# A change to a kernel

A Trainium2 kernel in raw Bass. Each change is traced through the code before it is run; then its result is given, and at the end why.

## The inputs

From the reference program:

~~~python
D_MODEL = 1024
BATCH = 1
SEQ = 256
DEPTH = 1
N_MIXERS = 2
RMS_EPS = 1e-6
GN_EPS = 1e-6
NEG_INF = -1e30
NSA_HEADS = 16
NSA_HEAD_DIM = 64
NSA_KV_GROUPS = 4
NSA_Q_PER_GROUP = NSA_HEADS // NSA_KV_GROUPS
NSA_WIDTH = NSA_HEADS * NSA_HEAD_DIM
NSA_KV_WIDTH = NSA_KV_GROUPS * NSA_HEAD_DIM
CMP_BLOCK = 32
CMP_STRIDE = 16
CMP_HIDDEN = 256
SLC_BLOCK = 64
SLC_TOPN = 16
SLC_Q_BLOCK = 32
WIN_SIZE = 512
WIN_Q_BLOCK = 128
FORCED_SCORE = 1e3
NSA_PROJ = NSA_WIDTH + 6 * NSA_KV_WIDTH + 3 * NSA_HEADS + 3 * NSA_WIDTH
REL_BUCKETS = 32
REL_MAX_DIST = 128
RET_HEADS = 4
RET_QK_DIM = 256
RET_V_DIM = 512
RET_QK_WIDTH = RET_HEADS * RET_QK_DIM
RET_WIDTH = RET_HEADS * RET_V_DIM
RET_CHUNK = 128
ROPE_BASE = 10000.0
RET_PROJ = 2 * RET_QK_WIDTH + 2 * RET_WIDTH
DEPTH_2 = 2
D_MIX = D_MODEL
SB_WIDTH = D_MIX // 2
CONV_WIDTH = D_MIX - SB_WIDTH
SB_HEAD_DIM = 64
SB_HEADS = SB_WIDTH // SB_HEAD_DIM
CONV_K = 3
Q_BLOCK = 128
D_FF = 7 * D_MODEL // 2
N_EXPERTS = 8
TOP_K = 2
def setup_inputs(seed=0):
    out = dict(first_inputs(seed))
    for name, value in second_inputs(seed + 1).items():
        if name != "x":
            out[name + "_2"] = value
    return out
def setup_inputs(seed=0):
    import zlib
    import numpy as np
    out = dict(_drawn_inputs(seed))
    spreads = {}
    factors = {'q_norm_g_2': 5.585,
     'k_norm_g_2': 4.736,
     'conv_b_2': 3.216,
     'attn_out_g_2': 2.892,
     'ple_norm_g_2': 81.075,
     'conv_out_g_2': 3.533,
     'ffn_norm_g_2': 4.069}
    for name, (base, spread) in spreads.items():
        noise = np.random.default_rng([zlib.crc32(name.encode()), seed]).standard_normal(out[name].shape)
        drawn = base * np.exp(spread * noise) if base else spread * noise
        out[name] = __import__('jax').numpy.asarray(drawn.astype(out[name].dtype))
    for name, factor in factors.items():
        out[name] = (out[name] * factor).astype(out[name].dtype)
    return out
~~~

## The kernel

This version passes the check below. Parts that the changes do not touch are left out, as marked.

~~~python
from contextlib import ExitStack
import numpy as np
import concourse.bass as bass
from concourse import mybir
F32 = mybir.dt.float32
F32R = mybir.dt.float32r
I32 = mybir.dt.int32
U32 = mybir.dt.uint32
ALU = mybir.AluOpType
ACT = mybir.ActivationFunctionType
AX = mybir.AxisListType.X
P = 128
S = 256
NT = S // P
D = 1024
KD = D // P
NB = 512
KU = 4
NH, DH, NG = 16, 64, 4
# ... lines 20 to 30 left out
NFB = FF // NB
NE = 8
EPS = 1e-6
RAW = 6
SPL = 3
AHEAD = SPL - 1
UNITS_ROUND = 2 * NFB * 2 + FF // (KU * P) * 2
# ... lines 38 to 50 left out
    def block(m, c0, n=NB, kt=KD):
        return [(m, k, min(KU, kt - k), c0, n) for k in range(0, kt, KU)]
# ... lines 53 to 76 left out
    before = nsa + mix(0) + ffn("dense_w1_2", "dense_w3_2", "dense_w2_2") + ple(0) + mix(1)
    return before, ffn("moe_w1_2", "moe_w3_2", "moe_w2_2"), ple(1)
def first_unit_of():
    at, out = 0, {}
# ... lines 81 to 87 left out
def build(nc, t, out):
    U = first_unit_of()
    B = {}
# ... lines 91 to 94 left out
        B[name] = nblk
# ... lines 96 to 107 left out
    before, per_round, after = weight_units()
    assert len(before) == U["ffn1"] and len(per_round) == UNITS_ROUND
    with ExitStack() as ctx:
        def sb(name, shape, dt=F32, scope=ctx):
            return scope.enter_context(nc.sbuf_tensor(name, shape, dt))
        def fill(name, used, scope=ctx):
            used = -(-used // 32) * 32
            if used % LINE:
                sb(name, [P, (LINE - used % LINE) // 4], scope=scope)
        fill("front", FRONT)
        raw = sb("raw", [P, RAW, KU * NB])
        whi = sb("whi", [P, SPL, KU * NB], F32R)
        wlo = sb("wlo", [P, SPL, KU * NB], F32R)
        h = sb("h", [P, NT, D])
        tok = sb("tok", [P, NT, D])
        xh = sb("xh", [P, KD, S], F32R)
        xl = sb("xl", [P, KD, S], F32R)
        con = sb("con", [P, SMALL_WORDS])
        fill("con_end", 4 * SMALL_WORDS)
# ... lines 127 to 133 stand in the diff
        ogain = part("ogain").rearrange("p (i k) -> p i k", k=KD)
# ... lines 135 to 145 stand in the diff
                XW = 2 * (CB // 2) * NG * NC_
                XT = XW + P - NG * NC_
                xw = sb("xw", [P, XT], scope=a)
            bias = sb("bias", [P, NH, S], scope=nsa)
# ... lines 150 to 202 left out
        with ExitStack() as ff:
# ... lines 204 to 206 left out
            with ExitStack() as a:
                hTh = sb("hTh", [P, FF // P, S], F32R, scope=a)
                hTl = sb("hTl", [P, FF // P, S], F32R, scope=a)
                zeros = sb("zeros", [P, D], scope=a)
# ... lines 211 to 227 stand in the diff
                ends = sb("ends", [P, 2, NT], scope=a)
                rowi = sb("rowi", [P, 2, NT], U32, scope=a)
# ... lines 230 to 235 stand in the diff
            with ExitStack() as a:
                ptTh = sb("ptTh", [P, 2, S], F32R, scope=a)
# ... lines 238 to 240 left out
        ps = ctx.enter_context(nc.psum_tensor("ps", [P, 8, NB], F32))
# ... lines 242 to 245 left out
        def sem(name, each_round=0):
            per[name] = each_round
            return ctx.enter_context(nc.semaphore(name))
        unit_loaded = [sem(f"unit_loaded{s}", 16 * UNITS_ROUND // RAW) for s in range(RAW)]
        high_done, low_done, half_used = (sem(n, 2 * UNITS_ROUND) for n in ("high_done", "low_done", "half_used"))
        banks_free = [sem(f"banks_free{i}", BLOCKS_ROUND // 2) for i in range(2)]
        hidden_turned, hidden_high, hidden_low = (
            sem(n, NFB) for n in ("hidden_turned", "hidden_high", "hidden_low"))
        act_step, dve_step = sem("act_step"), sem("dve_step")
        gate_made = sem("gate_made")
        hidden_made = sem("hidden_made")
        pick_done = sem("pick_done")
        zeros_set = sem("zeros_set")
        rows_cleared = sem("rows_cleared")
        rows_ready = sem("rows_ready")
# ... lines 261 to 263 left out
        last_stored = [sem(f"last_stored{half}") for half in range(2)]
# ... lines 265 to 273 stand in the diff
        h_turned = sem("h_turned")
# ... lines 275 to 295 left out
        logit_shift = sem("logit_shift")
        root_done = sem("root_done")
        factor_done = sem("factor_done")
# ... lines 299 to 303 left out
        xh_done = sem("xh_done")
# ... lines 305 to 328 left out
        ln_done = sem("ln_done")
# ... lines 330 to 337 stand in the diff
        slots_counted = sem("slots_counted")
        h_normed = sem("h_normed")
# ... lines 340 to 343 left out
        xl_done = sem("xl_done")
# ... lines 345 to 356 left out
        mix_squares = sem("mix_squares")
# ... lines 358 to 365 stand in the diff
            def at(self, semaphore, n):
                k = per[semaphore.name]
                return n if self.r is None or not k else self.r * k + n
# ... lines 369 to 371 left out
            def freed(self, b):
                count = len([x for x in range(b % 2, b + 1, 2) if x not in z_blocks])
                return self.at(banks_free[b % 2], count)
        def pair(b):
            return 2 * (b % 2)
        dense_diag, dense_cols = tok[:, 0, 0:S], tok[:, 0, S:2 * S]
        def turned_place(k, j):
            if k == 3:
                bank = 4 + j // KU + 2 * (j % KU // 2)
            else:
                bank = 4 + j // 2
# ... lines 383 to 388 stand in the diff
            return st[:, 8 + T:9 + T]
        def unit_columns(v, post):
            if (v >= U["ffn1"]) != post:
                return KU * NB if v >= U["o1"] else before[v][2] * before[v][4]
            _, _, nk, _, n = after[v - U["ffn1"]] if post else before[v]
# ... lines 394 to 398 left out
        def _(sp):
# ... lines 400 to 416 left out
            def store(half, n, semaphore):
                sp.wait_ge(y_copied, g.at(y_copied, 2))
                sp.dma_start(y_dram[half][bass.ds(n, 1)].rearrange("a p n -> p (a n)"),
                             yo[:, half * NB:(half + 1) * NB]).then_inc(semaphore, 16)
            def round_loads(r, e):
                g.r = r
                for j, unit in enumerate(per_round):
                    load(U["ffn1"] + j, unit, e)
                    if j == NFB:
                        for half in range(2):
# ... lines 427 to 433 stand in the diff
                round_loads(r, r)
            g.r = None
            sp.wait_ge(rounds_known, 1)
            rounds = sp.value_load(nround[0:1, 0:1], min_val=NE, max_val=2 * NE)
# ... lines 438 to 453 left out
        def _(pool):
# ... lines 455 to 469 left out
            for i in range(2):
                pool.wait_ge(mixl_done, 2 * i + 2)
                small(p_loaded, pt_in[:], t["pt"][i])
                if i == 0:
# ... lines 474 to 476 left out
                    pool.dma_start(tokens_dram.rearrange("a p d -> p a d"),
                                   zeros[:].unsqueeze(1).broadcast_to([P, 2 * NE + 1, D])).then_inc(rows_cleared, 16)
                    for half in range(2):
# ... lines 480 to 485 stand in the diff
                for k in range(2):
                    pool.indirect_dma_start(tokens_dram.rearrange("a p d -> (a p) d"),
                                            bass.IndirectOffsetOnAxis(ap=rowi[:, k, T:T + 1], axis=0),
                                            tok[:, T, :], None).then_inc(dispatched, 16)
# ... lines 490 to 498 left out
        def _(act):
            g = Prog()
            def step(ins):
                g.n += 1
                ins.then_inc(act_step, 1)
                act.wait_ge(act_step, g.n)
            AC = nc.scalar.activation
            def split_to(u):
                while g.split <= u:
                    v = g.split
                    n = unit_columns(v, g.post)
                    act.wait_ge(unit_loaded[v % RAW], g.at(unit_loaded[v % RAW], 16 * (v // RAW + 1)))
                    for half in range(2):
                        if v >= SPL:
                            last = half if unit_columns(v - SPL, g.post) == n else 1
                            act.wait_ge(half_used, g.at(half_used, 2 * (v - SPL) + last + 1))
                        c = slice(half * n // 2, (half + 1) * n // 2)
                        AC(whi[:, v % SPL, c], raw[:, v % RAW, c], ACT.Copy).then_inc(high_done, 1)
                    g.split += 1
            def root(k):
# ... lines 519 to 522 left out
                AC(st[:, 2:4], st[:, 0:2], ACT.Sqrt, scale=1.0 / D, bias=epst[:, 0:1])\
                    .then_inc(root_done, 1)
            def turned_high(k, half):
                act.wait_ge(h_turned, 2 * k + half - 1)
# ... lines 527 to 532 stand in the diff
                split_to(u + 1)
                turned_high(k, 1)
                root(k)
# ... lines 536 to 664 left out
                def turn(f):
                    act.wait_ge(hidden_turned, g.at(hidden_turned, f + 1))
                    AC(mTh[:, f * KU:(f + 1) * KU, :], ps[:, 6 + f % 2, :].rearrange("p (k n) -> p k n", k=KU),
                       ACT.Copy).then_inc(hidden_high, 1)
# ... lines 669 to 682 left out
            def mix(i):
# ... lines 684 to 737 left out
                for j in range(2):
                    ins = AC(xh[:, mix_tile(2 + j), :].rearrange("p (t n) -> p t n", t=NT), pv_place(j), ACT.Copy,
                             scale=ogain[:, i, 2 + j:3 + j])
# ... lines 741 to 746 left out
            def ple(i):
                ub, bb = U[f"ple{i}"], B[f"ple{i}"]
                start(3 * i + 3, ub)
                for j in range(2):
# ... lines 751 to 753 left out
                    if j == 0:
                        act.wait_ge(p_loaded, 16 * (i + 1))
                        AC(ptTh[:], pt_in[:], ACT.Copy).then_inc(ph_done, 1)
                split_to(ub + 5)
            act.wait_ge(con_loaded, 16)
            mix(0)
# ... lines 760 to 778 stand in the diff
            with act.Fori(0, rounds) as r:
                g.r = r
                expert(lambda: split_gathered(1))
                for half in range(2):
                    act.wait_ge(rows_stored[half], g.at(rows_stored[half], 16))
                for half in range(2):
                    act.wait_ge(half_used, g.at(half_used, 2 * (U["ffn1"] + UNITS_ROUND - 1 + half)))
                    AC(yo[:, half * NB:(half + 1) * NB], ps[:, 4 + half, :], ACT.Copy).then_inc(y_copied, 1)
# ... lines 787 to 792 left out
        def _(dve):
            g = Prog()
            def step(ins):
                g.n += 1
                ins.then_inc(dve_step, 1)
                dve.wait_ge(dve_step, g.n)
            V = nc.vector
            def split_to(u):
                while g.split <= u:
                    v = g.split
                    n = unit_columns(v, g.post)
                    for half in range(2):
                        dve.wait_ge(high_done, g.at(high_done, 2 * v + half + 1))
                        c = slice(half * n // 2, (half + 1) * n // 2)
                        V.tensor_tensor(wlo[:, v % SPL, c], raw[:, v % RAW, c], whi[:, v % SPL, c].bitcast(F32),
                                        ALU.subtract).then_inc(low_done, 1)
                    g.split += 1
            def invert_root(k):
# ... lines 811 to 822 stand in the diff
                    ins = V.scalar_tensor_tensor(out=xl[:, j, :], in0=xt[:, j, :], scalar=gains[:, 0, j:j + 1],
                                                 in1=xh[:, j, :].bitcast(F32), op0=ALU.mult, op1=ALU.subtract)
                ins.then_inc(xl_done, 1)
# ... lines 826 to 1038 left out
                def turn(f):
                    dve.wait_ge(hidden_high, g.at(hidden_high, NFB + f + 1))
                    k = slice(f * KU, (f + 1) * KU)
                    V.tensor_tensor(mTl[:, k, :], ps[:, 6 + f % 2, :].rearrange("p (k n) -> p k n", k=KU),
                                    mTh[:, k, :].bitcast(F32), ALU.subtract).then_inc(hidden_low, 1)
# ... lines 1044 to 1063 left out
            def mix(i):
# ... lines 1065 to 1146 left out
                def add_part(b):
                    j = (b - B[f"o{i}"]) % 2
                    dve.wait_ge(half_used, g.through(b))
                    for T in range(NT):
                        c = slice(j * NB, (j + 1) * NB)
# ... lines 1152 to 1157 stand in the diff
                dve.wait_ge(mix_sums, 2 * i + 1)
                V.tensor_copy(st[:, 24:26], ps[:, pair(B[f"o{i}"] + 1), 0:NT]).then_inc(conv_sums_copied, 1)
# ... lines 1160 to 1170 left out
                k, nu = 3 * i + 2, U[f"ffn{i}"]
                dve.wait_ge(mix_root, 2 * i + 2)
# ... lines 1173 to 1182 stand in the diff
                turned_low(3 * i + 3, 0)
                split_to(ub + 1)
                turned_low(3 * i + 3, 1)
# ... lines 1186 to 1189 left out
                V.tensor_tensor(ptTl[:], pt_in[:], ptTh[:].bitcast(F32), ALU.subtract).then_inc(pl_done, 1)
                for j in range(2):
                    split_to(min(ub + 2 * j + 1 + AHEAD, ub + 5))
                for j in range(2):
# ... lines 1194 to 1202 left out
                    dve.wait_ge(banks_free[b % 2], g.freed(b))
                    c = slice(j * NB, (j + 1) * NB)
                    V.tensor_tensor(h[:, :, c], h[:, :, c], pm[:], ALU.add).then_inc(h_half, 1)
                dve.wait_ge(h_half, 2 * i + 2)
            mix(0)
            split_to(U["ffn0"] + 2)
            invert_root(2)
# ... lines 1210 to 1304 stand in the diff
                expert(lambda: split_gathered(1))
            g.r = rounds
            for half in range(2):
                c = slice(half * NB, (half + 1) * NB)
# ... lines 1309 to 1321 left out
        def _(pe):
            g = Prog()
            mm = nc.tensor.matmul
            def turn(dst, src, idn=None):
                return nc.tensor.transpose(dst, src, ident if idn is None else idn)
# ... lines 1327 to 1348 left out
            def block(u, b, hi, lo, kt=KD, n=NB, nt=NT, units=None, norm=None, between=None):
                bank = pair(b)
                outs = [ps[:, bank + T, 0:n] for T in range(nt)]
                start_block(b)
                ku = units or KU
# ... lines 1354 to 1360 stand in the diff
                             (lambda: turn_rows(norm, 1)) if norm and i == 0 else None)
            def start_block(b):
                back = b - 2 if b - 2 not in z_blocks else B["z"] - (2 if (b - B["z"]) % 2 == 0 else 1)
                if back >= 0:
                    pe.wait_ge(banks_free[back % 2], g.freed(back))
# ... lines 1366 to 1371 left out
            def turn_rows(k, half):
                if k == 1:
# ... lines 1374 to 1389 stand in the diff
                .then_inc(tab_product, 1)
# ... lines 1391 to 1396 left out
            X = (tile_of(xh), tile_of(xl))
# ... lines 1398 to 1542 left out
            def unit_T(u, b, v, norm=None):
# ... lines 1544 to 1550 stand in the diff
                        turn_rows(norm, 1)
                    ks = range(half * KU // 2, (half + 1) * KU // 2)
                    pe.wait_ge(high_done, g.at(high_done, 2 * u + half + 1))
# ... lines 1554 to 1568 left out
            def dense():
                ub, bb = U["ffn0"], B["ffn0"]
# ... lines 1571 to 1586 left out
            def expert(x, hx, extra):
                ub, bb = U["ffn1"], B["ffn1"]
                def turn_hidden(f):
                    pe.wait_ge(banks_free[(bb + 2 * f + 1) % 2], g.freed(bb + 2 * f + 1))
                    if f >= 2:
                        pe.wait_ge(hidden_low, g.at(hidden_low, NFB + f - 1))
# ... lines 1593 to 1600 stand in the diff
                u, nk = ub + 4 * NFB, FF // P
                for k0 in range(0, nk, KU):
                    if k0 == 0:
                        pe.wait_ge(hidden_low, g.at(hidden_low, 2 * NFB - 1))
                        pe.wait_ge(y_copied, g.at(y_copied, 2))
# ... lines 1606 to 1614 left out
            def mix(i):
# ... lines 1616 to 1641 left out
                def stick(hb):
                    pe.wait_ge(sp_done, 2 * i + hb + 1)
                    for a in range(4):
                        for o, w_, x in (((0, S), ntri, (0, S)), ((S, S + P), ntri, (S, S + P)),
                                         ((P, S), nones, (S, S + P)), ):
                            mm(ps[:, 4 + a, o[0]:o[1]], w_, spb[:, a, x[0]:x[1]], start=False, stop=False,
                               skip_group_check=True)
                        for c in (0, S):
                            ins = mm(ps[:, 4 + a, c:c + P], ident, negm, start=False, stop=c == S,
                                     skip_group_check=True)
# ... lines 1652 to 1663 left out
                def sums(bank, j0):
                    for T in range(NT):
                        for j in range(j0, j0 + KU):
# ... lines 1667 to 1677 stand in the diff
                scores(0)
# ... lines 1679 to 1693 left out
                pe.wait_ge(mix_squares, 2 * i + 2)
# ... lines 1695 to 1702 stand in the diff
                    turn_rows(6, 0)
                block(ub, bb, *X, norm=3 * i + 3)
                block(ub + 2, bb + 1, *X)
                pe.wait_ge(pl_done, i + 1)
                for j in range(2):
                    block(ub + 4 + j, bb + 2 + j, tile_of(ptTh), tile_of(ptTl), kt=2)
            mix(0)
# ... lines 1710 to 1750 stand in the diff
            M = (lambda k, T: mTh[:, k, :], lambda k, T: mTl[:, k, :])
            with pe.Fori(0, rounds) as r:
                g.r = r
                pe.wait_ge(gather_low, g.at(gather_low, 1))
# ... lines 1755 to 1767 left out
def square_constants():
# ... lines 1769 to 1775 stand in the diff
    square = np.concatenate([np.asarray(x, np.float32) for x in parts], axis=1)
    return square, np.asarray(tril, np.float32), np.asarray(diag, np.float32)
# ... lines 1778 to 1793 left out
    before, per_round, after = weight_units()
# ... lines 1795 to 1811 left out
    square, tril, diag = square_constants()
# ... lines 1813 to 1831 left out
    return np.ascontiguousarray(np.concatenate(list(parts.values()), axis=1), np.float32)
# ... lines 1833 to 1864 left out
~~~

## The check

Each version is built for the chip and then run in the instruction-level simulator with its race detector on. The run must end, and the outputs must be finite and agree with the reference within bounds. A version can fail by a data race, a semaphore race, a deadlock, NaN or inf, wrong values, a read of memory that it has not written, or a refusal by the build. The simulator fills memory that was never written with NaN and refuses most reads of bytes that still belong to an earlier tile. The race detector takes semaphore waits and drains, with what follows from them, as order. Queue order serves between TensorE's matmuls and transposes, except in the row-tile case below; on another engine it does not order a compute instruction's write after an earlier compute instruction's read, whatever the distance. It also counts as data races, when nothing orders them, two engines on one PSUM bank and 32-partition quadrant, reads included; two matmuls from different row tiles of one tiling mode into one bank and quadrant; and two Pool instructions in which different Q7 cores both read or both write the same 16 partitions, the cores being counted from each operand's start partition. A wait on an engine's compute instruction covers its earlier compute instructions. Most reads of SBUF or PSUM bytes last written under another tensor's name are refused, padding included.

## Change 1, to the kernel above

~~~diff
--- before.py
+++ after.py
@@ -127,7 +127,7 @@
         def part(name):
             a, n = SMALL[name]
             return con[:, a:a + n]
-        ident, ntri, nones, negm, stri, ones, iota = (part("square")[:, i * P:(i + 1) * P] for i in range(7))
+        ident, ntri, nones, negm, stri, ones, place_ = (part("square")[:, i * P:(i + 1) * P] for i in range(7))
         keep = stri
         tril8, bdiag = part("tril"), part("diag")
         gains = part("gains").rearrange("p (i k) -> p i k", k=KD)
@@ -135,11 +135,10 @@
         qkg = part("qkg").rearrange("p (i j) -> p i j", j=2)
         convw = part("convw").rearrange("p (i k j) -> p i k j", i=2, j=4)
         rw = part("rw").rearrange("p (k e) -> p k e", e=NE)
-        rws = sb("rws", [P, KD, 2, NE], F32R)
         st = sb("st", [P, 64])
         epst = sb("epst", [P, 1])
         nround = sb("nround", [1, 1], I32)
-        fill("common_end", 512 + 256 + 32 + 32)
+        fill("common_end", 256 + 32 + 32)
         with ExitStack() as nsa:
             with ExitStack() as a:
                 kc2 = sb("kc2", [P, NT, 2 * NG, 2, DH], scope=a)
@@ -211,17 +210,17 @@
             with ExitStack() as a:
                 mTh = sb("mTh", [P, FF // P, P], F32R, scope=a)
                 mTl = sb("mTl", [P, FF // P, P], F32R, scope=a)
-                xnh = sb("xnh", [P, NT, D], F32R, scope=a)
-                xnl = sb("xnl", [P, NT, D], F32R, scope=a)
+                router_x = sb("router_x", [P, KD, S], scope=a)
                 xgh = sb("xgh", [P, KD, P], F32R, scope=a)
                 xgl = sb("xgl", [P, KD, P], F32R, scope=a)
                 yo = sb("yo", [P, D], scope=a)
                 xin = sb("xin", [P, D], scope=a)
-                pick = sb("pick", [P, NT, P], F32R, scope=a)
+                pick = sb("pick", [P, NT, P], scope=a)
                 lg = sb("lg", [P, NT, NE], scope=a)
                 cmpa = sb("cmpa", [P, NT, NE, NE], scope=a)
                 cmpb = sb("cmpb", [P, NT, NE, NE], scope=a)
-                sel = sb("sel", [P, NT, NE], scope=a)
+                rank = sb("rank", [P, NT, NE], scope=a)
+                sel = sb("sel", [P, NT, NE], F32R, scope=a)
                 gw = sb("gw", [P, NT, NE], scope=a)
                 slot = sb("slot", [P, NT, NE], scope=a)
                 rowf = sb("rowf", [P, 2, NT, NE], scope=a)
@@ -230,6 +229,7 @@
                 rowy = sb("rowy", [P, 2, NT], U32, scope=a)
                 gk = sb("gk", [P, 2, NT], scope=a)
                 cnt = sb("cnt", [P, NE + 4], scope=a)
+                order = sb("order", [P, 2, P], F32R, scope=a)
             with ExitStack() as a:
                 sb("hidden_words", [P, 2 * FF], scope=a)
                 yg = sb("yg", [P, 2, NT, D], scope=a)
@@ -265,9 +265,9 @@
         y_copied = sem("y_copied", 2)
         y_fetched = [sem(f"y_fetched{half}") for half in range(2)]
         h_combined = sem("h_combined")
-        gathered = sem("gathered", 1)
-        gather_high = sem("gather_high", 1)
-        gather_low = sem("gather_low", 1)
+        gathered = sem("gathered", 2)
+        gather_high = sem("gather_high", 2)
+        gather_low = sem("gather_low", 2)
         rounds_known = sem("rounds_known")
         h_half = sem("h_half")
         stored = sem("stored")
@@ -330,8 +330,12 @@
         mix_root = sem("mix_root")
         mixh_done = sem("mixh_done")
         ph_done = sem("ph_done")
-        router_high = sem("router_high")
-        xn_high = sem("xn_high")
+        order_set = sem("order_set")
+        router_x_act = sem("router_x_act")
+        router_x_dve = sem("router_x_dve")
+        router_squares = sem("router_squares")
+        router_mean = sem("router_mean")
+        h_row = sem("h_row")
         router_logits = sem("router_logits")
         sel_done = sem("sel_done")
         gate_exp = sem("gate_exp")
@@ -358,8 +362,6 @@
         mixl_done = sem("mixl_done")
         p_loaded = sem("p_loaded")
         pl_done = sem("pl_done")
-        router_low = sem("router_low")
-        xn_low = sem("xn_low")
         class Prog:
             def __init__(self):
                 self.r, self.n, self.split, self.post = None, 0, 0, False
@@ -383,6 +385,10 @@
             return ps[:, bank, (j % 2) * S:(j % 2 + 1) * S]
         def pv_place(j):
             return ps[:, 4 + 2 * j:6 + 2 * j, 3 * P:4 * P]
+        def nth(k):
+            return k - (k > 5)
+        def gathered_place(j):
+            return ps[:, 6 + j // KU, (j % KU) * P:(j % KU + 1) * P]
         def mix_tile(j):
             return (j + KU) % KD
         def factor(T):
@@ -427,7 +433,7 @@
                             store(half, r, rows_stored[half])
                     if j == 2 * NFB:
                         sp.wait_ge(dispatched, 64)
-                        sp.wait_ge(gathered, g.at(gathered, 1))
+                        sp.wait_ge(gathered, g.at(gathered, 2))
                         sp.dma_start(xin[:], tokens_dram[bass.ds(r + 1, 1)].rearrange("a p d -> p (a d)"))\
                             .then_inc(xin_loaded, 16)
             with sp.Fori(0, NE) as r:
@@ -480,6 +486,8 @@
                         pool.dma_start(y_dram[half][NE + 1:2 * NE + 1].rearrange("a p n -> p a n"),
                                        zeros[:, 0:NB].unsqueeze(1).broadcast_to([P, NE, NB]))\
                             .then_inc(rows_cleared, 16)
+            pool.wait_ge(router_logits, 1)
+            pool.memset(yo[:], 0.0).then_inc(y_copied, 2)
             pool.wait_ge(rows_cleared, 48)
             pool.wait_ge(rows_ready, 1)
             for T in range(NT):
@@ -527,6 +535,36 @@
                 for j in range(half * KU, (half + 1) * KU):
                     ins = AC(xh[:, j, :], turned_place(k, j), ACT.Copy, scale=gains[:, k, j:j + 1])
                 ins.then_inc(xh_done, 1)
+            def start_router(u):
+                AC(order[:], part("square")[:, 4 * P:6 * P].rearrange("p (a n) -> p a n", a=2), ACT.Copy)\
+                    .then_inc(order_set, 1)
+                split_to(u + 1)
+                for half in range(2):
+                    b = B["o1"] + 2 + half
+                    c = slice(half * NB, (half + 1) * NB)
+                    for T in range(NT):
+                        if half and T == 0:
+                            act.wait_ge(h_row, 1)
+                        else:
+                            act.wait_ge(banks_free[b % 2], g.freed(b))
+                        o = 32 + 2 * half + T
+                        ins = AC(tok[:, T, c], h[:, T, c], ACT.Square, accum_out=st[:, o:o + 1])
+                    if half == 0:
+                        ins.then_inc(router_squares, 1)
+                    act.wait_ge(h_turned, 10 + half - 1)
+                    for j in range(half * KU, half * KU + 2):
+                        ins = AC(router_x[:, j, :], turned_place(5, j), ACT.Copy, scale=gains[:, 5, j:j + 1])
+                    ins.then_inc(router_x_act, 1)
+                act.wait_ge(router_x_act, 2)
+                act.wait_ge(router_mean, 1)
+                for T in range(NT):
+                    ins = AC(st[:, 2 + T:3 + T], st[:, 34 + T:35 + T], ACT.Sqrt, scale=1.0 / D,
+                             bias=st[:, 36 + T:37 + T])
+                ins.then_inc(root_done, 1)
+                act.wait_ge(factor_done, 6)
+                for T in range(NT):
+                    ins = AC(tok[:, T, :], h[:, T, :], ACT.Copy, scale=factor(T))
+                ins.then_inc(h_normed, 1)
             def start(k, u):
                 split_to(u)
                 turned_high(k, 0)
@@ -760,19 +798,18 @@
             start(2, U["ffn0"])
             dense()
             ple(0)
-            AC(rws[:, :, 0, :], rw[:], ACT.Copy).then_inc(router_high, 1)
             mix(1)
-            start(5, U["ffn1"])
-            act.wait_ge(h_normed, 1)
-            AC(xnh[:], tok[:], ACT.Copy).then_inc(xn_high, 1)
+            start_router(U["ffn1"])
             act.wait_ge(logit_shift, 1)
-            AC(gw[:], gw[:], ACT.Exp).then_inc(gate_exp, 1)
+            for T in range(NT):
+                ins = AC(gw[:, T], gw[:, T], ACT.Exp, scale=factor(T))
+            ins.then_inc(gate_exp, 1)
             def split_gathered(n):
-                act.wait_ge(gathered, g.at(gathered, n + 1))
-                for j in range(KD):
-                    ins = AC(xgh[:, j, :], ps[:, 6 + j // 4, (j % 4) * P:(j % 4 + 1) * P], ACT.Copy,
-                             scale=gains[:, 5, j:j + 1])
-                ins.then_inc(gather_high, 1)
+                for half in range(2):
+                    act.wait_ge(gathered, g.at(gathered, 2 * n + half + 1))
+                    for j in range(half * KU, (half + 1) * KU):
+                        ins = AC(xgh[:, j, :], gathered_place(j), ACT.Copy, scale=gains[:, 5, j:j + 1])
+                    ins.then_inc(gather_high, 1)
             split_gathered(0)
             act.wait_ge(rounds_known, 1)
             rounds = act.value_load(nround[0:1, 0:1], min_val=NE, max_val=2 * NE)
@@ -811,12 +848,17 @@
                 dve.wait_ge(root_done, k + 1)
                 V.reciprocal(st[:, 8:10], st[:, 2:4]).then_inc(factor_done, 1)
             def turned_low(k, half):
-                dve.wait_ge(xh_done, 2 * k + half + 1)
+                dve.wait_ge(xh_done, 2 * nth(k) + half + 1)
                 for j in range(half * KU, (half + 1) * KU):
                     ins = V.scalar_tensor_tensor(out=xl[:, j, :], in0=turned_place(k, j),
                                                  scalar=gains[:, k, j:j + 1], in1=xh[:, j, :].bitcast(F32),
                                                  op0=ALU.mult, op1=ALU.subtract)
                 ins.then_inc(xl_done, 1)
+            def router_columns(half):
+                dve.wait_ge(h_turned, 10 + half - 1)
+                for j in range(half * KU + 2, (half + 1) * KU):
+                    ins = V.tensor_scalar(router_x[:, j, :], turned_place(5, j), gains[:, 5, j:j + 1], None, ALU.mult)
+                ins.then_inc(router_x_dve, 1)
             for half in range(2):
                 dve.wait_ge(xh_done, half + 1)
                 for j in range(half * KU, (half + 1) * KU):
@@ -1152,6 +1194,8 @@
                         ins = V.scalar_tensor_tensor(out=h[:, T, c], in0=ps[:, pair(b) + T, :],
                                                      scalar=st[:, 28 + T:29 + T], in1=h[:, T, c], op0=ALU.mult,
                                                      op1=ALU.add)
+                        if T == 0 and b == B["o1"] + 3:
+                            ins.then_inc(h_row, 1)
                     ins.then_inc(banks_free[b % 2], 1)
                 dve.wait_ge(conv_high, i + 1)
                 low_part(KU, 2 * KU, mixed, conv_low)
@@ -1173,10 +1217,21 @@
                 dve.wait_ge(banks_free[(B[f"o{i}"]) % 2], g.freed(B[f"o{i}"]))
                 dve.wait_ge(banks_free[(B[f"o{i}"] + 1) % 2], g.freed(B[f"o{i}"] + 1))
                 step(V.reciprocal(st[:, 28:30], st[:, 26:28]))
-                for j in range(2):
-                    add_part(B[f"o{i}"] + 2 + j)
-                    split_to(nu + j)
-                    turned_low(k, j)
+                if i == 0:
+                    for j in range(2):
+                        add_part(B["o0"] + 2 + j)
+                        split_to(nu + j)
+                        turned_low(k, j)
+                else:
+                    split_to(nu)
+                    add_part(B["o1"] + 2)
+                    split_to(nu + 1)
+                    router_columns(0)
+                    dve.wait_ge(router_squares, 1)
+                    V.tensor_scalar(st[:, 36:38], st[:, 32:34], 1.0 / D, EPS, ALU.mult, ALU.add)\
+                        .then_inc(router_mean, 1)
+                    add_part(B["o1"] + 3)
+                    router_columns(1)
             def ple(i):
                 ub, bb = U[f"ple{i}"], B[f"ple{i}"]
                 split_to(ub)
@@ -1210,95 +1265,79 @@
             spread_factor(2, dense_diag)
             dense()
             ple(0)
-            dve.wait_ge(router_high, 1)
-            V.tensor_tensor(rws[:, :, 1, :], rw[:], rws[:, :, 0, :].bitcast(F32), ALU.subtract)\
-                .then_inc(router_low, 1)
             mix(1)
             invert_root(5)
-            dve.wait_ge(factor_done, 6)
-            for T in range(NT):
-                ins = V.tensor_scalar(tok[:, T, :], h[:, T, :], factor(T), None, ALU.mult)
-            ins.then_inc(h_normed, 1)
             dve.wait_ge(router_logits, 1)
-            for T in range(NT):
-                ins = V.tensor_scalar(lg[:, T], ps[:, 0, 2 * T * NE:(2 * T + 1) * NE], factor(T), None, ALU.mult)
-            step(ins)
-            for T in range(NT):
-                ins = V.scalar_tensor_tensor(out=lg[:, T], in0=ps[:, 0, (2 * T + 1) * NE:(2 * T + 2) * NE],
-                                             scalar=factor(T), in1=lg[:, T], op0=ALU.mult, op1=ALU.add)
-            step(ins)
+            step(V.tensor_copy(lg[:].rearrange("p t e -> p (t e)"), ps[:, 4, 0:NT * NE]))
             other = lg[:].unsqueeze(2).broadcast_to([P, NT, NE, NE])
             own = lg[:].unsqueeze(3).broadcast_to([P, NT, NE, NE])
-            for T in range(NT):
-                V.tensor_tensor(cmpa[:, T], other[:, T], own[:, T], ALU.is_gt)
-                ins = V.tensor_tensor(cmpb[:, T], other[:, T], own[:, T], ALU.is_equal)
-            step(ins)
-            for T in range(NT):
-                ins = V.tensor_tensor(cmpb[:, T], cmpb[:, T], tril8.rearrange("p (a b) -> p a b", a=NE), ALU.mult)
-            step(ins)
+            lower = tril8.rearrange("p (a b) -> p a b", a=NE).unsqueeze(1).broadcast_to([P, NT, NE, NE])
+            V.tensor_tensor(cmpa[:], other, own, ALU.is_gt)
+            step(V.tensor_tensor(cmpb[:], other, own, ALU.is_equal))
+            step(V.tensor_tensor(cmpb[:], cmpb[:], lower, ALU.mult))
             step(V.tensor_tensor(cmpa[:], cmpa[:], cmpb[:], ALU.add))
-            step(V.tensor_reduce(sel[:].rearrange("p t e -> p (t e)"),
+            step(V.tensor_reduce(rank[:].rearrange("p t e -> p (t e)"),
                                    cmpa[:].rearrange("p t a b -> p (t a) b"), AX, ALU.add))
-            V.tensor_scalar(sel[:], sel[:], 2.0, None, ALU.is_lt).then_inc(sel_done, 1)
+            V.tensor_scalar(sel[:], rank[:], 2.0, None, ALU.is_lt).then_inc(sel_done, 1)
+            chosen = sel[:].bitcast(F32)
+            step(V.tensor_reduce(st[:, 12:14], lg[:], AX, ALU.max))
+            V.tensor_tensor(gw[:], lg[:], st[:, 12:14].unsqueeze(2).broadcast_to([P, NT, NE]), ALU.subtract)\
+                .then_inc(logit_shift, 1)
             dve.wait_ge(sel_done, 1)
-            step(V.tensor_reduce(st[:, 12:14], lg[:], AX, ALU.max))
-            for T in range(NT):
-                ins = V.tensor_scalar(gw[:, T], lg[:, T], st[:, 12 + T:13 + T], None, ALU.subtract)
-            ins.then_inc(logit_shift, 1)
-            dve.wait_ge(xn_high, 1)
-            V.tensor_tensor(xnl[:], tok[:], xnh[:].bitcast(F32), ALU.subtract).then_inc(xn_low, 1)
             dve.wait_ge(slots_counted, 1)
-            V.tensor_scalar(slot[:], ps[:, 1, 0:NT * NE].rearrange("p (t e) -> p t e", t=NT), 1.0, None, ALU.add)
-            step(V.tensor_reduce(cnt[:, NE:NE + 1], ps[:, 1, NT * NE:NT * NE + NE], AX, ALU.max))
-            step(V.tensor_tensor(slot[:], slot[:], sel[:], ALU.mult))
-            step(V.tensor_scalar(slot[:], slot[:], 1.0, None, ALU.subtract))
-            step(V.tensor_scalar(cnt[:, NE + 1:NE + 2], cnt[:, NE:NE + 1], float(P), float(NE), ALU.is_gt, ALU.mult))
-            step(V.tensor_scalar(cnt[:, NE + 2:NE + 3], cnt[:, NE + 1:NE + 2], float(NE), None, ALU.add))
-            V.tensor_copy(nround[:], cnt[0:1, NE + 2:NE + 3]).then_inc(rounds_known, 1)
+            step(V.scalar_tensor_tensor(out=slot[:], in0=ps[:, 1, 0:NT * NE].rearrange("p (t e) -> p t e", t=NT),
+                                        scalar=1.0, in1=chosen, op0=ALU.add, op1=ALU.mult))
             def make_pick():
                 for T in range(NT):
-                    ins = V.tensor_scalar(pick[:, T, :], iota, slot[:, T, 0:1], None, ALU.is_equal)
+                    ins = V.tensor_scalar(pick[:, T, :], place_, slot[:, T, 0:1], None, ALU.is_equal)
                 ins.then_inc(pick_done, 1)
+            def count_rounds():
+                dve.wait_ge(slots_counted, 2)
+                step(V.tensor_reduce(cnt[:, NE:NE + 1], ps[:, 1, NT * NE:NT * NE + NE], AX, ALU.max))
+                step(V.tensor_scalar(cnt[:, NE + 1:NE + 2], cnt[:, NE:NE + 1], float(P), float(NE), ALU.is_gt,
+                                     ALU.mult))
+                step(V.tensor_scalar(cnt[:, NE + 2:NE + 3], cnt[:, NE + 1:NE + 2], float(NE), None, ALU.add))
+                V.tensor_copy(nround[:], cnt[0:1, NE + 2:NE + 3]).then_inc(rounds_known, 1)
             def make_rows():
                 low, high = rowf[:, 0], rowf[:, 1]
-                step(V.tensor_scalar(low, slot[:], float(P), float((NE - 1) * P), ALU.is_ge, ALU.mult))
+                step(V.tensor_scalar(low, slot[:], float(P + 1), float((NE - 1) * P), ALU.is_ge, ALU.mult))
                 step(V.tensor_tensor(low, low, slot[:], ALU.add))
-                step(V.scalar_tensor_tensor(out=low, in0=iota[:, 0:NE].unsqueeze(1).broadcast_to([P, NT, NE]),
+                step(V.scalar_tensor_tensor(out=low, in0=place_[:, 0:NE].unsqueeze(1).broadcast_to([P, NT, NE]),
                                             scalar=float(P), in1=low, op0=ALU.mult, op1=ALU.add))
-                V.scalar_tensor_tensor(out=high, in0=low, scalar=1.0, in1=sel[:], op0=ALU.add, op1=ALU.mult)
-                step(V.scalar_tensor_tensor(out=low, in0=low, scalar=float(2 * NE * P), in1=sel[:], op0=ALU.subtract,
-                                            op1=ALU.mult))
+                V.tensor_tensor(high, low, chosen, ALU.mult)
+                step(V.scalar_tensor_tensor(out=low, in0=low, scalar=float((2 * NE + 1) * P + 1), in1=chosen,
+                                            op0=ALU.subtract, op1=ALU.mult))
                 V.tensor_reduce(ends[:, 0], low, AX, ALU.min)
                 step(V.tensor_reduce(ends[:, 1], high, AX, ALU.max))
                 V.tensor_tensor(low, low, ends[:, 0].unsqueeze(2).broadcast_to([P, NT, NE]), ALU.is_equal)
                 step(V.tensor_tensor(high, high, ends[:, 1].unsqueeze(2).broadcast_to([P, NT, NE]), ALU.is_equal))
                 V.tensor_scalar(rowi[:, 0], ends[:, 0], float(2 * NE * P), None, ALU.add)
-                V.tensor_scalar(rowi[:, 1], ends[:, 1], 1.0, None, ALU.subtract)
+                V.tensor_scalar(rowi[:, 1], ends[:, 1], float(P + 1), None, ALU.subtract)
                 V.tensor_scalar(rowy[:, 0], ends[:, 0], float((2 * NE + 1) * P), None, ALU.add)
-                V.tensor_scalar(rowy[:, 1], ends[:, 1], float(P - 1), None, ALU.add).then_inc(rows_ready, 1)
+                V.tensor_scalar(rowy[:, 1], ends[:, 1], 1.0, None, ALU.subtract).then_inc(rows_ready, 1)
                 step(V.tensor_tensor(rowf[:], rowf[:], gw[:].unsqueeze(1).broadcast_to([P, 2, NT, NE]), ALU.mult))
                 V.tensor_reduce(gk[:].rearrange("p k t -> p (k t)"), rowf[:].rearrange("p k t e -> p (k t) e"), AX,
                                 ALU.add)
             def split_gathered(n):
-                dve.wait_ge(gather_high, g.at(gather_high, n + 1))
-                for j in range(KD):
-                    ins = V.scalar_tensor_tensor(
-                        out=xgl[:, j, :], in0=ps[:, 6 + j // 4, (j % 4) * P:(j % 4 + 1) * P],
-                        scalar=gains[:, 5, j:j + 1], in1=xgh[:, j, :].bitcast(F32), op0=ALU.mult,
-                        op1=ALU.subtract)
-                ins.then_inc(gather_low, 1)
-            dve.wait_ge(rounds_known, 1)
+                for half in range(2):
+                    dve.wait_ge(gather_high, g.at(gather_high, 2 * n + half + 1))
+                    for j in range(half * KU, (half + 1) * KU):
+                        ins = V.scalar_tensor_tensor(
+                            out=xgl[:, j, :], in0=gathered_place(j), scalar=gains[:, 5, j:j + 1],
+                            in1=xgh[:, j, :].bitcast(F32), op0=ALU.mult, op1=ALU.subtract)
+                    ins.then_inc(gather_low, 1)
             make_pick()
+            count_rounds()
             dve.wait_ge(gate_exp, 1)
-            step(V.tensor_tensor(gw[:], gw[:], sel[:], ALU.mult))
+            step(V.tensor_tensor(gw[:], gw[:], chosen, ALU.mult))
             step(V.tensor_reduce(st[:, 14:16], gw[:], AX, ALU.add))
             step(V.reciprocal(st[:, 16:18], st[:, 14:16]))
             for T in range(NT):
                 ins = V.tensor_scalar(gw[:, T], gw[:, T], st[:, 16 + T:17 + T], None, ALU.mult)
             step(ins)
-            V.memset(yo[:], 0.0).then_inc(y_copied, 2)
+            make_rows()
             split_gathered(0)
-            make_rows()
+            dve.wait_ge(rounds_known, 1)
             rounds = dve.value_load(nround[0:1, 0:1], min_val=NE, max_val=2 * NE)
             with dve.Fori(0, rounds) as r:
                 g.r = r
@@ -1354,7 +1393,7 @@
                 nu = -(-kt // ku)
                 for i in range(nu):
                     if norm is not None:
-                        pe.wait_ge(xl_done, 2 * norm + i + 1)
+                        pe.wait_ge(xl_done, 2 * nth(norm) + i + 1)
                     if i and between:
                         between()
                     products(u + i, min(ku, kt - i * ku), n, hi, lo, i * ku, outs, i == 0, i == nu - 1,
@@ -1374,16 +1413,25 @@
                     pe.wait_ge(h_ready, half + 1)
                 elif k in (2, 5):
                     b = B[f"o{k // 3}"] + 2 + half
-                    pe.wait_ge(banks_free[b % 2], g.freed(b))
+                    if (k, half) == (5, 1):
+                        pe.wait_ge(h_row, 1)
+                    else:
+                        pe.wait_ge(banks_free[b % 2], g.freed(b))
                 elif k == 3:
                     pe.wait_ge(h_ready, 2 + half + 1)
                 elif k == 4:
                     pe.wait_ge(h_half, half + 1)
                 elif k == 6:
                     pe.wait_ge(h_combined, half + 1)
-                for j in range(half * KU, (half + 1) * KU):
-                    for T in range(NT):
-                        ins = turn(turned_place(k, j)[:, T * P:(T + 1) * P], h[:, T, j * P:(j + 1) * P])
+                js = range(half * KU, (half + 1) * KU)
+                if (k, half) == (5, 1):
+                    pairs = [(j, T) for T in range(NT) for j in js]
+                else:
+                    pairs = [(j, T) for j in js for T in range(NT)]
+                for j, T in pairs:
+                    if (k, half, j, T) == (5, 1, KU, 1):
+                        pe.wait_ge(banks_free[b % 2], g.freed(b))
+                    ins = turn(turned_place(k, j)[:, T * P:(T + 1) * P], h[:, T, j * P:(j + 1) * P])
                 ins.then_inc(h_turned, 1)
             pe.wait_ge(oh_loaded, 16)
             mm(ps[0:NH, 4, 0:LREV], tabx[:], oh[:, 512:512 + LREV], start=True, stop=True)\
@@ -1544,7 +1592,7 @@
                 if v == 0:
                     start_block(b)
                 if norm is not None:
-                    pe.wait_ge(xl_done, 2 * norm + v + 1)
+                    pe.wait_ge(xl_done, 2 * nth(norm) + v + 1)
                 wh, wl = split_view(u, KU, NB)
                 for half in range(2):
                     if norm is not None and v == 0 and half:
@@ -1593,8 +1641,10 @@
                     for k in range(KU):
                         ins = turn(ps[:, 6 + f % 2, k * P:(k + 1) * P], ht[:, 0, k * P:(k + 1) * P])
                     ins.then_inc(hidden_turned, 1)
+                def second_half():
+                    pe.wait_ge(gather_low, g.at(gather_low, 2))
                 for f in range(NFB):
-                    block(ub + 4 * f, bb + 2 * f, *x, nt=1)
+                    block(ub + 4 * f, bb + 2 * f, *x, nt=1, between=second_half if f == 0 else None)
                     if f:
                         turn_hidden(f - 1)
                     block(ub + 4 * f + 2, bb + 2 * f + 1, *x, nt=1)
@@ -1667,11 +1717,11 @@
                             ins = mm(ps[:, bank, T:T + 1], mixs[:, j, T * P:(T + 1) * P], ones[:, 0:1],
                                      start=j == j0, stop=j == j0 + KU - 1)
                     ins.then_inc(mix_sums, 1)
-                def project(j):
+                def project(j, middle=None):
                     b = B[f"o{i}"] + j
                     start_block(b)
                     products(U[f"o{i}"] + j, KU, NB, *X, 0 if j < 2 else KU,
-                             [ps[:, pair(b) + T, :] for T in range(NT)], True, True)
+                             [ps[:, pair(b) + T, :] for T in range(NT)], True, True, middle)
                 unit_T(iu + 6, ib + 3, 0)
                 unit_T(iu + 7, ib + 3, 1)
                 pe.wait_ge(qkT_done, i + 1)
@@ -1695,8 +1745,11 @@
                 pe.wait_ge(mixl_done, 2 * i + 2)
                 sums(7, 0)
                 project(2)
-                turn_rows(3 * i + 2, 0)
-                project(3)
+                if i == 0:
+                    turn_rows(2, 0)
+                    project(3)
+                else:
+                    project(3, lambda: turn_rows(5, 0))
             def ple(i):
                 ub, bb = U[f"ple{i}"], B[f"ple{i}"]
                 if i:
@@ -1710,41 +1763,46 @@
             dense()
             ple(0)
             mix(1)
-            turn_rows(5, 1)
-            pe.wait_ge(router_low, 1)
+            def keep_busy(n):
+                for _ in range(n):
+                    mm(ps[:, 5, :], order[:, 1, :], whi[:, U["ffn1"] % SPL, 0:NB], start=True, stop=True)
+            pe.wait_ge(order_set, 1)
+            for half in range(2):
+                if half:
+                    turn_rows(5, 1)
+                pe.wait_ge(router_x_act, half + 1)
+                pe.wait_ge(router_x_dve, half + 1)
+                for k in range(half * KU, (half + 1) * KU):
+                    for T in range(NT):
+                        ins = mm(ps[:, 4, T * NE:(T + 1) * NE], router_x[:, k, T * P:(T + 1) * P], rw[:, k, :],
+                                 start=k == 0 and T == 0, stop=k == KD - 1, skip_group_check=True)
+            ins.then_inc(router_logits, 1)
+            pe.wait_ge(high_done, 2 * U["ffn1"] + 2)
+            keep_busy(6)
             pe.wait_ge(banks_free[(B["o1"] + 2) % 2], g.freed(B["o1"] + 2))
             pe.wait_ge(banks_free[(B["o1"] + 3) % 2], g.freed(B["o1"] + 3))
-            for half in range(2):
-                pe.wait_ge(xl_done, 11 + half)
-                for k in range(half * KU, (half + 1) * KU):
-                    for T in range(NT):
-                        a, b = xh[:, k, T * P:(T + 1) * P], xl[:, k, T * P:(T + 1) * P]
-                        mm(ps[:, 0, 2 * T * NE:(2 * T + 2) * NE], a, rws[:, k].rearrange("p a e -> p (a e)"),
-                           start=k == 0 and T == 0, stop=False, skip_group_check=True)
-                        ins = mm(ps[:, 0, 2 * T * NE:(2 * T + 1) * NE], b, rws[:, k, 0, :], start=False,
-                                 stop=k == KD - 1, skip_group_check=True)
-            ins.then_inc(router_logits, 1)
             pe.wait_ge(sel_done, 1)
-            mm(ps[:, 1, 0:NE], stri, sel[:, 0, :], start=True, stop=True)
-            mm(ps[:, 1, NE:2 * NE], stri, sel[:, 1, :], start=True, stop=False)
-            mm(ps[:, 1, NE:2 * NE], ones, sel[:, 0, :], start=False, stop=True)
-            mm(ps[:, 1, 2 * NE:3 * NE], ones, sel[:, 0, :], start=True, stop=False)
-            mm(ps[:, 1, 2 * NE:3 * NE], ones, sel[:, 1, :], start=False, stop=True).then_inc(slots_counted, 1)
-            def gathered_place(j):
-                return ps[:, 6 + j // 4, (j % 4) * P:(j % 4 + 1) * P]
+            mm(ps[:, 1, 0:NE], order[:, 0, :], sel[:, 0, :], start=True, stop=True)
+            mm(ps[:, 1, NE:2 * NE], order[:, 0, :], sel[:, 1, :], start=True, stop=False)
+            mm(ps[:, 1, NE:2 * NE], order[:, 1, :], sel[:, 0, :], start=False, stop=True).then_inc(slots_counted, 1)
+            mm(ps[:, 1, 2 * NE:3 * NE], order[:, 1, :], sel[:, 0, :], start=True, stop=False)
+            mm(ps[:, 1, 2 * NE:3 * NE], order[:, 1, :], sel[:, 1, :], start=False, stop=True).then_inc(slots_counted, 1)
+            keep_busy(3)
             def turn_tokens():
                 pe.wait_ge(xin_loaded, g.at(xin_loaded, 16))
                 pe.wait_ge(hidden_low, g.at(hidden_low, 2 * NFB))
-                for j in range(KD):
-                    ins = turn(gathered_place(j), xin[:, j * P:(j + 1) * P])
+                for half in range(2):
+                    for j in range(half * KU, (half + 1) * KU):
+                        ins = turn(gathered_place(j), xin[:, j * P:(j + 1) * P])
+                    ins.then_inc(gathered, 1)
+            pe.wait_ge(pick_done, 1)
+            pe.wait_ge(h_normed, 1)
+            for half in range(2):
+                for j in range(half * KU, (half + 1) * KU):
+                    for T in range(NT):
+                        ins = mm(gathered_place(j), tok[:, T, j * P:(j + 1) * P], pick[:, T, :], start=T == 0,
+                                 stop=T == 1)
                 ins.then_inc(gathered, 1)
-            pe.wait_ge(pick_done, 1)
-            pe.wait_ge(xn_low, 1)
-            for j in range(KD):
-                for T in range(NT):
-                    mm(gathered_place(j), xnh[:, T, j * P:(j + 1) * P], pick[:, T, :], start=T == 0, stop=False)
-                    ins = mm(gathered_place(j), xnl[:, T, j * P:(j + 1) * P], pick[:, T, :], start=False, stop=T == 1)
-            ins.then_inc(gathered, 1)
             pe.wait_ge(rounds_known, 1)
             rounds = pe.value_load(nround[0:1, 0:1], min_val=NE, max_val=2 * NE)
             G = (lambda k, T: xgh[:, k, :], lambda k, T: xgl[:, k, :])
@@ -1769,7 +1827,7 @@
     i = np.arange(P)
     r, c = i[:, None], i[None, :]
     parts = [r == c, -1.0 * (r >= c), -np.ones((P, P)), np.where(r >= c, -1e30, 0.0), r < c,
-             np.ones((P, P)), np.broadcast_to(c, (P, P))]
+             np.ones((P, P)), np.broadcast_to(c + 1, (P, P))]
     e = np.arange(NE)
     tril = np.broadcast_to((e[None, :] < e[:, None]).reshape(1, 64), (P, 64))
     diag = (r // NC_ == e[None, :]) & (r < 8 * NC_)
~~~

### Trace

1. The hunks, in order.
- `iota` becomes `place_`; `rws` goes, and `common_end` drops its 512 bytes.
- `xnh` and `xnl` go; `router_x`, `rank` and `order` (F32R) arrive; `pick` becomes F32 and `sel` F32R.
- `gathered`, `gather_high` and `gather_low` count 2 a round; six new semaphores; `nth`, `gathered_place`.
- SP waits `gathered` at 2r+2; Pool takes over `memset(yo)`.
- ACT: `start_router`; `Exp` scaled by `factor(T)`; `split_gathered` by halves.
- DVE: `router_columns`, `h_row`, a new tail of `mix(1)`, logits from bank 4, 1-based `slot`, `count_rounds`, new `make_rows` constants.
- PE: `nth` in the `xl_done` waits; `turn_rows(5, 1)` reordered; `second_half`; `turn_rows(5, 0)` inside `project(3)`; router into bank 4; `keep_busy` into bank 5; two `slots_counted` increments in bank 1; gather by halves.
- The seventh constant becomes `c + 1`.

2. Space. Out go `xnh` and `xnl` (2 × 8192 bytes) and `rws` (512). In come `router_x` (8192), `order` (1024) and `rank` (64). The total falls. What earlier scopes held at these addresses is in lines left out.

3. Do ACT and DVE meet in one bank while reading `turned_place(5, j)`, bank `4 + j // 2`? Half 0: ACT j = 0, 1 in bank 4, DVE j = 2, 3 in bank 5. Half 1: ACT j = 4, 5 in bank 6, DVE j = 6, 7 in bank 7. Both wait `h_turned` at 9 and 10, which equals `2 * k + half - 1` for k = 5. `turn_rows(5, 1)` writes banks 6 and 7 only. No bank is shared.

4. Early reads of `h`. `h_row` sits on the T = 0 instruction of `add_part(B["o1"] + 3)` and `banks_free` on the T = 1 instruction, one increment each. ACT squares `h[:, 0, 512:1024]` after `h_row` and T = 1 after `banks_free`. PE's pairs run T = 0 for j = 4..7, then wait `banks_free` at (j = 4, T = 1), the first T = 1 pair. Each read follows its writer.

5. The norm. The accumulators land in `st` columns 32, 33 (half 0) and 34, 35 (half 1). DVE reads 32:34 after `router_squares` and writes sum/D + EPS into 36:38. ACT's `Sqrt` reads 34 + T after `act.wait_ge(router_x_act, 2)`, which covers its own squares, and the bias after `router_mean`. The result is sqrt(total/D + EPS). `root_done` reaches 6 as `invert_root(5)` needs, and the `tok` copy and the `Exp` follow `factor_done` at 6. With k = 5 no longer counted in `xh_done` and `xl_done`, `nth(6) = 5` gives waits 11 and 12.

6. Router matmul into `ps[:, 4, 0:16]`. It waits `router_x_act` at 1, so ACT's reads of bank 4 are complete. Only k = 0, T = 0 has `start`. The Trainium skill, "PSUM — Partial Sum Buffer", says that this clears the written-bits of the whole bank, so the T = 1 group in columns 8:16 overwrites first and then adds. The transposes between the halves touch banks 6 and 7. Operands `router_x` and `rw` are both F32 in SBUF; `router_x` has j = 0, 1, 4, 5 from ACT and 2, 3, 6, 7 from DVE. Ranking raw logits keeps the order, since the factor is positive.

7. `keep_busy` writes bank 5, last read by `router_columns(0)`, which `router_x_dve` covers. DVE meanwhile copies from bank 4. `order` is covered by `order_set` and `whi` by `high_done` at `2 * U["ffn1"] + 2`. Both operands are F32R.

8. Bank 1, the slot counts. PE issues five matmuls after `sel_done`:
- mm1 writes columns 0:8.
- mm2 and mm3 write 8:16; mm3 has `.then_inc(slots_counted, 1)`, value 1.
- mm4 and mm5 write `ps[:, 1, 2 * NE:3 * NE]`, columns 16:24; mm5 raises the value to 2.

No PE wait stands between mm3 and mm4. DVE runs `dve.wait_ge(slots_counted, 1)` and then reads `in0=ps[:, 1, 0:NT * NE]`, columns 0:16, on all 128 partitions. Is that read ordered with mm4 and mm5? The wait at 1 covers mm3 and earlier only. The wait at 2 stands in `count_rounds`, after the read and after `make_pick`. In the other direction, PE's next wait on DVE is `pick_done`, after mm5 and `keep_busy(3)`. Before the change the single increment was on mm5, so the same wait at 1 covered all five. The outputs have 128 partitions, so all four quadrants of bank 1 are written. The same skill page warns that a TensorE write and a VectorE read collide in one bank and quadrant even on disjoint columns, and the check counts two engines on one bank and quadrant as a data race. Nothing printed orders the pair, on any schedule: a PSUM bank conflict.

9. Row arithmetic. `slot` is count + 1 for chosen experts and 0 otherwise; `place_` runs 1..128, so `pick` matches only chosen tokens. With row = count + 128e (plus 896 when `slot` ≥ 129), `low` = row + 129. Subtracting 17 × 128 + 1 = 2177 gives row − 2048, so `rowi[:, 0]` = row and `rowy[:, 0]` = row + 128. From `high`, `rowi[:, 1]` = row and `rowy[:, 1]` = row + 128. In `make_rows` the write of `low` follows the read of `low` into `high` with no wait between them; this lies after step 8 in DVE's stream and cannot be met first.

10. Gather halves. j = 0..3 go to bank 6 and j = 4..7 to bank 7. ACT reads bank 6 at `gathered` 1 while PE writes bank 7; DVE reads bank 6 at `gather_high` 1 while ACT reads bank 7. PE's first writes follow `router_x_act` and `router_x_dve` at 2. In round r, ACT and DVE wait 2r+3 and 2r+4, PE waits `gather_low` at 2r+1 and, through `second_half`, 2r+2 before k = 4..7 and before `turn_hidden(0)` rewrites bank 6. For r = 0: 3, 4, 1, 2; r = 7: 17, 18, 15, 16; r = 15: 33, 34, 31, 32. SP reloads `xin` at 2r+2, after the previous `turn_tokens`. The counts agree.

11. Removed waits and progress. `h_normed` now comes from ACT, and PE waits it before reading `tok`. `dve.wait_ge(rounds_known, 1)` moved to just before `value_load`. Pool's `memset(yo)` raises `y_copied` to 2, as SP's `store` requires. `turn_rows(5, 0)` inside `project(3)` needs `add_part(B["o1"] + 2)`, which needs `project(2)` and `split_to(nu)`; the unit numbering and the place where `products` calls `middle` are left out. The printed waits form no cycle.

12. Weighing. No printed operand or size calls for a refusal by the build, and the values and counts are consistent. The one certain fault is in step 8: DVE reads bank 1 at `slots_counted` 1 while mm4 and mm5 write bank 1 unordered. The pair in step 9 comes later. The forecast is a data race by PSUM bank conflict on bank 1.

Verdict before the run: it fails with a data race (chance of passing: 6 in 100).

### Result

The version failed with a data race.

~~~text
PsumBankConflict: PSUM bank conflict (core 0): DVE READ(ps) and the earlier PE WRITE(ps) both use PSUM bank 1, partitions 0-31, and nothing orders them: the earlier instruction is PE instruction #4359 and engine DVE is only synchronized with PE instructions through #4357.
Prior Instruction I-9449 :  PE Matmult out=[dt.float32@ps_set+528:[[4096, 128], [1, 8]]] in=[dt.float32r@sel_set+8:[[16, 128], [1, 8]], dt.float32r@order_set+128:[[256, 128], [1, 128]]] start_tensor_calc=False stop_tensor_calc=True tile_size=(128, 128) tile_position=(0, 0)  update:S[slots_counted]++1
Current Instruction I-3876 : DVE TensorScalarPtr wait:S[slots_counted]>=1 out=[dt.float32@slot_set:[[16, 128], [1, 16]]] in=[dt.float32@ps_set+512:[[4096, 128], [1, 16]], 1, dt.float32@sel_set:[[16, 128], [1, 16]]] op0=AluOpType.add reverse0=False op1=AluOpType.mult reverse1=False apply_transpose=False is_tensor_scalar_addr=False is_scalar_tensor_tensor=True is_tensor_tensor_scan=False negate_second_output=False  update:S[dve_step]++1
~~~

## Trying a fix

Step 8 found this fault. `I-9449`, PE #4359, is its mm5 (`ps_set+528`, bank 1, column 16); `I-3876` is the `slot` read of columns 0:16 behind `slots_counted>=1`, which synchronizes DVE only through #4357, mm3. The totals need another bank; waiting for 2 would undo the early slots.

~~~diff
--- before.py
+++ after.py
@@ -1294,5 +1294,5 @@
             def count_rounds():
                 dve.wait_ge(slots_counted, 2)
-                step(V.tensor_reduce(cnt[:, NE:NE + 1], ps[:, 1, NT * NE:NT * NE + NE], AX, ALU.max))
+                step(V.tensor_reduce(cnt[:, NE:NE + 1], ps[:, 3, 0:NE], AX, ALU.max))
                 step(V.tensor_scalar(cnt[:, NE + 1:NE + 2], cnt[:, NE:NE + 1], float(P), float(NE), ALU.is_gt,
                                      ALU.mult))
@@ -1786,6 +1786,6 @@
             mm(ps[:, 1, NE:2 * NE], order[:, 0, :], sel[:, 1, :], start=True, stop=False)
             mm(ps[:, 1, NE:2 * NE], order[:, 1, :], sel[:, 0, :], start=False, stop=True).then_inc(slots_counted, 1)
-            mm(ps[:, 1, 2 * NE:3 * NE], order[:, 1, :], sel[:, 0, :], start=True, stop=False)
-            mm(ps[:, 1, 2 * NE:3 * NE], order[:, 1, :], sel[:, 1, :], start=False, stop=True).then_inc(slots_counted, 1)
+            mm(ps[:, 3, 0:NE], order[:, 1, :], sel[:, 0, :], start=True, stop=False)
+            mm(ps[:, 3, 0:NE], order[:, 1, :], sel[:, 1, :], start=False, stop=True).then_inc(slots_counted, 1)
             keep_busy(3)
             def turn_tokens():
~~~

DVE then reads bank 1 while PE writes bank 3, and reads bank 3 only at `slots_counted` 2. The two `banks_free` waits before the counts release banks 0 to 3, and PE's `rounds_known` wait puts the expert blocks after the read. No count or space changes. The remaining risk is a fault this one hid, such as the unwaited rewrite of `low` after its read, though the passing version has that same pair. Chance of passing: 82 in 100.

The patched version passed the check.

The run confirms that moving the totals removes the conflict and that nothing it hid fails the check; the patched version was not run on a chip. The patch cures the fault: DVE can still form `slot` at `slots_counted` 1, so no overlap and no part of the change is given up. The cost is eight columns of bank 3. Raising DVE's first wait to 2 would also order the pair, but would give up the early start.

## Why change 1 failed

The rule that decides the case is printed with the check: two engines on one PSUM bank and 32-partition quadrant need an order, whatever the columns. Before the change the single increment of `slots_counted` sat on the fifth matmul, so the wait at 1 covered all five.

A chip would be harmed whenever the accesses overlap (not run): the Trainium skill, "PSUM — Partial Sum Buffer", states that a TensorE write and a VectorE read on disjoint columns of one bank and quadrant raise a collision error and can return wrong data.

The trace in hindsight. Step 8 decided it, and it holds: its account of which matmuls each value of `slots_counted` covers was enough to find the conflict.

The trace's second suspicion, in step 9, the write of `low` after its read into `high`, was not a fault for the check: the patched version leaves `make_rows` alone and passed. The same unwaited pair stood in the passing kernel; the trace missed that it was old. Steps 2 and 11 rested on left-out lines (earlier scopes, where `products` calls `middle`); the pass settles them for the simulator only.

To carry over. When a semaphore increment is moved earlier in a run of matmuls so that a reader can start sooner, list the matmuls that follow the new increment and that no wait orders after the read, and check their PSUM bank and quadrant against the reader's; disjoint columns do not separate them.
